# A change to a kernel

A Trainium2 kernel in Tile for eight cores. Each change is traced through the code before it is run; then its result is given, and at the end why.

## The reference

~~~python
import math
import jax, jax.numpy as jnp
from jax import lax
import numpy as np
D_MODEL = 1024
BATCH = 1
SEQ = 256
DEPTH = 1
PLE_DIM = 256
SGU_CHUNK = 128
SGU_GROUPS = 8
SGU_WIDTH = D_MODEL
SGU_GROUP_DIM = SGU_WIDTH // SGU_GROUPS
ATT_HEADS = 16
HEAD_DIM = 64
ATT_WIDTH = ATT_HEADS * HEAD_DIM
MOBA_BLOCK = 256
MOBA_TOPK = 3
Q_CHUNK = 64
REL_BUCKETS = 32
REL_MAX_DIST = 1024
D_FF = 4 * D_MODEL
EPS = 1e-6
SPLITS = (SGU_WIDTH, SGU_WIDTH, ATT_WIDTH, ATT_WIDTH, ATT_WIDTH, D_MODEL, D_MODEL)
IN_COLS = sum(SPLITS)
kernel_name = "hybrid_gmlp_moba_gated_block"
def rms_norm(x, g):
    xf = x.astype(jnp.float32)
    y = xf * lax.rsqrt(jnp.mean(xf * xf, axis=-1, keepdims=True) + EPS)
    return (y * g.astype(jnp.float32)).astype(x.dtype)
def layer_norm(x, g, b):
    xf = x.astype(jnp.float32)
    mu = jnp.mean(xf, axis=-1, keepdims=True)
    xc = xf - mu
    y = xc * lax.rsqrt(jnp.mean(xc * xc, axis=-1, keepdims=True) + EPS)
    return (y * g.astype(jnp.float32) + b.astype(jnp.float32)).astype(x.dtype)
def rel_bucket(dist):
    n = jnp.maximum(dist, 0)
    max_exact = REL_BUCKETS // 2
    nf = jnp.maximum(n, max_exact).astype(jnp.float32)
    large = max_exact + (jnp.log(nf / max_exact) / math.log(REL_MAX_DIST / max_exact)
                         * (REL_BUCKETS - max_exact)).astype(jnp.int32)
    large = jnp.minimum(large, REL_BUCKETS - 1)
    return jnp.where(n < max_exact, n, large)
def sgu_mixer(u, v, w_s, b_s, ln_g, ln_b):
    B, S, _ = u.shape
    nc = S // SGU_CHUNK
    v = layer_norm(v, ln_g, ln_b)
    vg = v.reshape(B, nc, SGU_CHUNK, SGU_GROUPS, SGU_GROUP_DIM)
    causal = jnp.tril(jnp.ones((SGU_CHUNK, SGU_CHUNK), dtype=bool))
    w = jnp.where(causal, w_s, 0).astype(v.dtype)
    mixed = jnp.einsum('gts,bnsgc->bntgc', w, vg) + b_s.T[None, None, :, :, None].astype(v.dtype)
    return u * mixed.reshape(B, S, SGU_WIDTH)
_gather_blocks = jax.vmap(jax.vmap(lambda blocks, idx: blocks[idx]))
def moba_attention(q, k, v, rel_bias):
    B, H, S, dh = q.shape
    nb = S // MOBA_BLOCK
    topk = min(MOBA_TOPK, nb)
    kb = k.reshape(B, H, nb, MOBA_BLOCK, dh)
    vb = v.reshape(B, H, nb, MOBA_BLOCK, dh)
    k_mean = jnp.mean(kb.astype(jnp.float32), axis=3).astype(k.dtype)
    scale = dh ** -0.5
    table = rel_bias.T
    h_idx = jnp.arange(H)[None, :, None, None, None]
    pos_in_block = jnp.arange(MOBA_BLOCK)
    n_chunks = S // Q_CHUNK
    q_chunks = q.reshape(B, H, n_chunks, Q_CHUNK, dh).transpose(2, 0, 1, 3, 4)
    n_sel = topk * MOBA_BLOCK
    def one_chunk(args):
        c, q_c = args
        q_pos = c * Q_CHUNK + jnp.arange(Q_CHUNK)
        own = (c * Q_CHUNK) // MOBA_BLOCK
        gate = jnp.einsum('bhqd,bhnd->bhqn', q_c, k_mean).astype(jnp.float32)
        gate = jnp.where(jnp.arange(nb) < own, gate, -jnp.inf)
        _, sel = lax.top_k(gate, topk)
        sel_valid = sel < own
        k_sel = _gather_blocks(kb, sel)
        v_sel = _gather_blocks(vb, sel)
        s_sel = jnp.einsum('bhqd,bhqkmd->bhqkm', q_c, k_sel).astype(jnp.float32) * scale
        k_pos_sel = sel[..., None] * MOBA_BLOCK + pos_in_block
        dist_sel = q_pos[:, None, None] - k_pos_sel
        s_sel = s_sel + table[h_idx, rel_bucket(dist_sel)].astype(jnp.float32)
        s_sel = jnp.where(sel_valid[..., None], s_sel, -jnp.inf)
        k_own = lax.dynamic_index_in_dim(kb, own, axis=2, keepdims=False)
        v_own = lax.dynamic_index_in_dim(vb, own, axis=2, keepdims=False)
        s_own = jnp.einsum('bhqd,bhmd->bhqm', q_c, k_own).astype(jnp.float32) * scale
        dist_own = q_pos[:, None] - (own * MOBA_BLOCK + pos_in_block)[None, :]
        s_own = s_own + table[:, rel_bucket(dist_own)].astype(jnp.float32)
        s_own = jnp.where(dist_own >= 0, s_own, -jnp.inf)
        s_all = jnp.concatenate([s_sel.reshape(B, H, Q_CHUNK, n_sel), s_own], axis=-1)
        probs = jax.nn.softmax(s_all, axis=-1).astype(v.dtype)
        p_sel = probs[..., :n_sel].reshape(B, H, Q_CHUNK, topk, MOBA_BLOCK)
        p_own = probs[..., n_sel:]
        return (jnp.einsum('bhqkm,bhqkmd->bhqd', p_sel, v_sel)
                + jnp.einsum('bhqm,bhmd->bhqd', p_own, v_own))
    out = lax.map(one_chunk, (jnp.arange(n_chunks), q_chunks))
    return out.transpose(1, 2, 0, 3, 4).reshape(B, H, S, dh)
def setup_float32(seed: int = 0) -> dict:
    key = jax.random.key(0)
    ks = jax.random.split(key, 20)
    f32 = jnp.float32
    nrm = lambda k, shape, s: jax.random.normal(k, shape, f32) * s
    L = DEPTH
    return {
        "x": nrm(ks[0], (BATCH, SEQ, D_MODEL), 1.0),
        "p": nrm(ks[1], (DEPTH, BATCH, SEQ, PLE_DIM), 1.0),
        "norm_mix_g": 1.0 + nrm(ks[2], (L, D_MODEL), 0.05),
        "w_in": nrm(ks[3], (L, D_MODEL, IN_COLS), D_MODEL ** -0.5),
        "w_sgu_spatial": nrm(ks[4], (L, SGU_GROUPS, SGU_CHUNK, SGU_CHUNK), SGU_CHUNK ** -0.5),
        "b_sgu_spatial": 1.0 + nrm(ks[5], (L, SGU_GROUPS, SGU_CHUNK), 0.1),
        "ln_v_g": 1.0 + nrm(ks[6], (L, SGU_WIDTH), 0.05),
        "ln_v_b": nrm(ks[7], (L, SGU_WIDTH), 0.02),
        "rel_bias": nrm(ks[8], (REL_BUCKETS, ATT_HEADS), 0.5),
        "w_out": nrm(ks[9], (L, D_MODEL, D_MODEL), D_MODEL ** -0.5),
        "norm_ffn_g": 1.0 + nrm(ks[10], (L, D_MODEL), 0.05),
        "w_ff1": nrm(ks[11], (L, D_MODEL, D_FF), D_MODEL ** -0.5),
        "w_ff2": nrm(ks[12], (L, D_FF, D_MODEL), D_FF ** -0.5),
        "norm_ple_g": 1.0 + nrm(ks[13], (L, D_MODEL), 0.05),
        "w_ple_gate": nrm(ks[14], (L, D_MODEL, D_MODEL), D_MODEL ** -0.5),
        "w_ple_proj": nrm(ks[15], (L, PLE_DIM, D_MODEL), PLE_DIM ** -0.5),
        "norm_final_g": 1.0 + nrm(ks[16], (D_MODEL,), 0.05),
    }
def reference_float32(x, p, norm_mix_g, w_in, w_sgu_spatial, b_sgu_spatial, ln_v_g, ln_v_b, rel_bias,
              w_out, norm_ffn_g, w_ff1, w_ff2, norm_ple_g, w_ple_gate, w_ple_proj, norm_final_g):
    B, S, _ = x.shape
    offsets = np.cumsum(SPLITS)[:-1].tolist()
    for i in range(DEPTH):
        h = rms_norm(x, norm_mix_g[i])
        proj = h @ w_in[i]
        za_u, za_v, q, k, v_att, g_a, g_b = jnp.split(proj, offsets, axis=-1)
        y_a = sgu_mixer(jax.nn.gelu(za_u), jax.nn.gelu(za_v), w_sgu_spatial[i], b_sgu_spatial[i],
                        ln_v_g[i], ln_v_b[i])
        heads = lambda t: t.reshape(B, S, ATT_HEADS, HEAD_DIM).transpose(0, 2, 1, 3)
        y_b = moba_attention(heads(q), heads(k), heads(v_att), rel_bias)
        y_b = y_b.transpose(0, 2, 1, 3).reshape(B, S, ATT_WIDTH)
        merged = jax.nn.sigmoid(g_a) * y_a + jax.nn.sigmoid(g_b) * y_b
        x = x + merged @ w_out[i]
        h = rms_norm(x, norm_ffn_g[i])
        x = x + jnp.square(jax.nn.relu(h @ w_ff1[i])) @ w_ff2[i]
        gate = jax.nn.sigmoid(rms_norm(x, norm_ple_g[i]) @ w_ple_gate[i])
        x = x + gate * (p[i] @ w_ple_proj[i])
    return rms_norm(x, norm_final_g)
_drawn_inputs = setup_float32
def setup_float32(seed=0):
    import zlib
    import numpy as np
    out = dict(_drawn_inputs(seed))
    spreads = {}
    factors = {'ln_v_g': 4.606, 'ln_v_b': 8.0, 'norm_ple_g': 25.019}
    for name, (base, spread) in spreads.items():
        noise = np.random.default_rng([zlib.crc32(name.encode()), seed]).standard_normal(out[name].shape)
        drawn = base * np.exp(spread * noise) if base else spread * noise
        out[name] = __import__('jax').numpy.asarray(drawn.astype(out[name].dtype))
    for name, factor in factors.items():
        out[name] = (out[name] * factor).astype(out[name].dtype)
    return out
def setup_inputs():
    return {k: jnp.asarray(v).astype(jnp.bfloat16) for k, v in setup_float32(0).items()}
def reference(**inputs):
    out = reference_float32(**{k: v.astype(jnp.float32) for k, v in inputs.items()})
    return jax.tree.map(lambda v: v.astype(jnp.bfloat16), out)
~~~

## The kernel

This version passes the check below.

~~~python
import numpy as np
import ml_dtypes
import concourse.bass as bass
from concourse import mybir
from concourse.replica_groups import get_hbm_peer
BF = mybir.dt.bfloat16
F32 = mybir.dt.float32
ALU = mybir.AluOpType
ACTF = mybir.ActivationFunctionType
AX = mybir.AxisListType
EngineType = mybir.EngineType
G = [list(range(8))]
EPS = 1e-6
NEG = -1e30
CORES = ("core_a", "core_b", "hbm")
def input_shard_spec():
    return {
        "w_sgu_spatial": (None, CORES, None, None),
        "b_sgu_spatial": (None, CORES, None),
        "ln_v_g": (None, CORES),
        "ln_v_b": (None, CORES),
        "rel_bias": (None, CORES),
        "w_out": (None, None, CORES),
        "norm_ffn_g": (None, CORES),
        "w_ff1": (None, None, CORES),
        "w_ff2": (None, CORES, None),
        "w_ple_proj": (None, None, CORES),
    }
def bucket_of(n):
    if n < 16:
        return n
    nf = np.float32(n)
    v = np.log(nf / np.float32(16)) / np.float32(np.log(64.0)) * np.float32(16)
    return min(16 + int(v), 31)
def consts():
    oh = np.zeros((33, 384), np.float32)
    for m in range(384):
        d = 255 - m
        oh[bucket_of(d) if d >= 0 else 32, m] = 1
    return oh
def kernel(tc, ins, outs):
    nc = tc.nc
    out = outs[0]
    oh_d = nc.inline_tensor(consts().astype(ml_dtypes.bfloat16), name="onehot_c")
    with (
        tc.sbuf_pool(name="sb", bufs=1) as sb,
        tc.psum_pool(name="pp", bufs=7) as pp,
        tc.manual_schedule(engines={EngineType.PE, EngineType.Activation, EngineType.DVE, EngineType.SP}),
    ):
        def ps(shape=(128, 512), dt=F32):
            return pp.tile(list(shape), dt, tag="ps", name="ps")
        def bcast(stream, out_ap, in_ap, **kw):
            with tc.collective(replica_groups=G, shared_outs=[out_ap], sems=1, stream=stream) as cc:
                (recv,) = cc.sems
                inc = cc.remote_dma_broadcast_einops(out_ap, in_ap, remote_sem=recv, **kw)
                cc.wait_inc(recv, inc, acquire=[out_ap])
        def swap(stream, outs2, in_ap):
            with tc.collective(replica_groups=G, shared_outs=[outs2], sems=1, stream=stream) as cc:
                (recv,) = cc.sems
                for arm in tc.SwitchCoreId([EngineType.Pool], n=128):
                    peer = get_hbm_peer(arm.pa)
                    for h in range(2):
                        pr = slice(64 * h, 64 * h + 64)
                        cc.remote_dma(outs2[pr, h, :], in_ap[pr, :], remote_sem=recv, pid=peer.peer_pid,
                                      routing_id=peer.peer_routing_id, dma_engine_mask=peer.peer_dma_mask)
                cc.wait_inc(recv, 32, acquire=[outs2])
        def after(dma, *insts):
            for i in insts:
                tc.add_manual_dep(dma.ins, i.ins.name,
                                  mybir.DependencyInfo(mybir.DependencyClass.Sync, mybir.DependencyReason.DATA),
                                  reason="queue order")
        xs = sb.tile([128, 2, 1024], BF, name="xs")
        ident = sb.tile([128, 128], BF, name="ident")
        vec = sb.tile([32, 128], BF, name="vec")
        tab = sb.tile([33, 2], BF, name="tab")
        oh = sb.tile([33, 384], BF, name="oh")
        jrev = sb.tile([128, 128], BF, name="jrev")
        sel = sb.tile([128, 2, 32], BF, name="sel")
        onesq = sb.tile([128, 128], BF, name="onesq")
        ws = sb.tile([128, 128], BF, name="ws")
        vec2 = sb.tile([32, 128], BF, name="vec2")
        rsb = sb.tile([2, 128], BF, name="rsb")
        lb1 = sb.tile([2, 128], BF, name="lb1")
        grp = sb.tile([128, 128], F32, name="grp")
        pf = sb.tile([128, 2, 256], BF, name="pf")
        gf = sb.tile([128, 256], BF, name="gf")
        dum = sb.tile([128, 512], BF, name="dum")
        ones = sb.tile([1, 128], BF, name="ones")
        nc.vector.memset(vec[:], 0.0)
        nc.vector.memset(tab[32:33, :], NEG)
        nc.vector.memset(onesq[:], 1.0)
        nc.gpsimd.affine_select(ident[:], onesq[:], [[-1, 128]], ALU.is_equal, 0.0, base=0, channel_multiplier=1)
        nc.gpsimd.affine_select(jrev[:], onesq[:], [[1, 128]], ALU.is_equal, 0.0, base=-127, channel_multiplier=1)
        nc.vector.memset(dum[:], 0.0)
        nc.vector.memset(vec2[:], 0.0)
        nc.vector.memset(lb1[:], 1.0)
        nc.vector.memset(ones[:], 1.0)
        nc.vector.memset(sel[:], 0.0)
        qk = sb.tile([128, 2, 2, 256], BF, name="qk")
        nc.vector.memset(qk[:], 0.0)
        dps = pp.tile([128, 512], F32, tag="dm", name="dm", bufs=1)
        def warm(n):
            for _ in range(n):
                nc.tensor.matmul(dps[:], dum[:, 0:128], dum[:], start=True, stop=True)
        nh = sb.tile([128, 2], F32, name="nh")
        nc.vector.memset(nh[:], -0.5)
        epst = sb.tile([128, 1], F32, name="epst")
        nc.vector.memset(epst[:], EPS)
        onesf = sb.tile([128, 128], F32, name="onesf")
        nc.gpsimd.memset(onesf[:], 1.0)
        def rsq(name, o, ms, n):
            t = sb.tile([128, n], F32, name=name + "_m")
            nc.vector.tensor_scalar(t[:], ms, EPS, None, ALU.add)
            nc.gpsimd.tensor_tensor(o, t[:], nh[:, 0:n], ALU.pow)
        pid_pe = nc.tensor.partition_id()
        warm(3)
        x0 = ins["x"][0]
        nc.sync.dma_start(out=xs[:, 0, :], in_=x0[0:128, :])
        nc.scalar.dma_start(out=xs[:, 1, :], in_=x0[128:256, :])
        nc.scalar.dma_start(out=vec[0:8, :], in_=ins["norm_mix_g"][0].rearrange("(k p) -> k p", p=128))
        pid = nc.sync.partition_id()
        gl = sb.tile([1, 1], F32, name="gl")
        nc.scalar.activation(gl[:], ones[0:1, 0:1], ACTF.Gelu_apprx_tanh)
        ssq = sb.tile([128, 4], F32, name="ssq")
        junk = sb.tile([128, 1024], BF, name="junk")
        junk2 = sb.tile([128, 1024], BF, name="junk2")
        dg = sb.tile([128, 2, 128], BF, name="dg")
        rx = sb.tile([128, 2], F32, name="rx")
        rxm = sb.tile([128, 2], F32, name="rxm")
        def sumsq(b):
            nc.scalar.activation(junk[:, 0:512], xs[:, b, 0:512], ACTF.Square, scale=1.0 / 32,
                                 accum_out=ssq[:, 2 * b:2 * b + 1])
            nc.vector.scalar_tensor_tensor(junk2[:, 0:512], xs[:, b, 512:1024], 1.0 / 1024, xs[:, b, 512:1024],
                                           ALU.mult, ALU.mult, accum_out=ssq[:, 2 * b + 1:2 * b + 2])
        wsrc = ins["w_in"][0].rearrange("(k p) (s r c) -> s p k r c", p=128, s=7, r=8)
        w = {}
        names = ["u", "v", "q", "k", "va", "ga", "gb"]
        wd = {}
        wpair = ins["w_in"][0].rearrange("(k p) c -> p k c", p=128)
        for nm in ["v", "qk", "va", "u", "ga", "gb"]:
            if nm == "qk":
                w[nm] = sb.tile([128, 8, 256], BF, name="w_" + nm)
                src = wpair[:, :, bass.ds(pid * 128 + (pid & 1) * 896 + 2048, 256)]
            else:
                s = names.index(nm)
                w[nm] = sb.tile([128, 8, 128], BF, name="w_" + nm)
                src = wsrc[s, :, :, bass.ds(pid, 1), :].rearrange("p k r c -> p k (r c)")
            if nm == "u":
                wd[nm] = nc.sync.dma_start(out=w[nm][:, 0:4, :], in_=src[:, 0:4, :])
                for h in range(2):
                    us = u_sb[h:h + 1, :]
                    hank = bass.AP(tensor=us.tensor, offset=us.offset, ap=[list(us.ap[0]), [1, 128], [1, 256]])
                    nc.sync.dma_start(out=hk[:, h, :], in_=hank)
                du2 = nc.sync.dma_start(out=w[nm][:, 4:8, :], in_=src[:, 4:8, :])
            else:
                wd[nm] = nc.sync.dma_start(out=w[nm][:], in_=src)
            if nm == "v":
                nc.sync.dma_start(out=tab[0:32, :], in_=ins["rel_bias"][:, :])
                nc.sync.dma_start(out=oh[:], in_=oh_d[:, :])
            if nm == "qk":
                hk = sb.tile([128, 2, 256], BF, name="hk")
                u_sb = sb.tile([2, 384], BF, name="u_sb")
                tps = [ps((128, 1024), BF) for _ in range(4)]
                vt_ps = ps((128, 1024), BF)
                u_ps = ps()
                def tr(b):
                    for k in range(8):
                        c0 = (k % 2) * 256 + b * 128
                        nc.tensor.transpose(tps[k // 2][:, c0:c0 + 128], xs[:, b, k * 128:(k + 1) * 128], ident[:])
                vT = sb.tile([128, 32], F32, name="vT")
                hT = sb.tile([128, 8, 256], BF, name="hT")
                def ev_dve(q):
                    nc.vector.tensor_tensor(hT[:, 2 * q:2 * q + 2, :],
                                            tps[q][:, 0:512].rearrange("p (k t) -> p k t", k=2),
                                            vT[:, 2 * q:2 * q + 2].unsqueeze(2).to_broadcast((128, 2, 256)), ALU.mult)
                def ev_act(q):
                    for k in (2 * q, 2 * q + 1):
                        c0 = (k % 2) * 256
                        nc.scalar.activation(hT[:, k, :], tps[q][:, c0:c0 + 256], ACTF.Copy, scale=vT[:, k:k + 1])
                tr(0)
                nc.tensor.transpose(vt_ps[:, 0:32], vec[:], ident[0:32, 0:32])
                tr(1)
                nc.tensor.matmul(u_ps[0:2, 0:384], tab[:], oh[:], start=True, stop=True)
                sumsq(0)
                sumsq(1)
                sq2 = ssq[:].rearrange("p (b z) -> p z b", z=2)
                nc.vector.scalar_tensor_tensor(rxm[:], sq2[:, 0, :], EPS, sq2[:, 1, :], ALU.add, ALU.add)
                irx = nc.gpsimd.tensor_tensor(rx[:], rxm[:], nh[:], ALU.pow)
                for dst, src in ((vec2[0:8, :], ins["norm_ple_g"][0].rearrange("(k p) -> k p", p=128)),
                                 (vec2[8:9, :], ins["norm_ffn_g"][:, :]), (vec2[9:10, :], ins["ln_v_g"][:, :]),
                                 (rsb[1:2, :], ins["b_sgu_spatial"][0]), (lb1[0:1, :], ins["ln_v_b"][:, :])):
                    after(nc.gpsimd.dma_start(out=dst, in_=src), irx)
                nc.vector.tensor_copy(vT[:], vt_ps[:, 0:32])
                ev_act(1)
                ev_dve(0)
                ev_dve(2)
                ev_act(3)
                nc.scalar.activation(u_sb[:], u_ps[0:2, 0:384], ACTF.Copy)
                for b in range(2):
                    nc.vector.tensor_scalar(dg[:, b, :], ident[:], rx[:, b:b + 1], None, ALU.mult)
            if nm == "va":
                nc.sync.dma_start(out=ws[:], in_=ins["w_sgu_spatial"][0, 0])
        after(wd["va"], wd["v"])
        after(wd["u"], wd["qk"])
        wo = sb.tile([128, 8, 128], BF, name="wo")
        wf1 = sb.tile([128, 8, 512], BF, name="wf1")
        wf2 = sb.tile([128, 4, 1024], BF, name="wf2")
        wg = sb.tile([128, 8, 1024], BF, name="wg")
        wp = sb.tile([128, 2, 128], BF, name="wp")
        dwo = nc.sync.dma_start(out=wo[:], in_=ins["w_out"][0].rearrange("(p k) n -> p k n", k=8))
        after(dwo, du2)
        nc.sync.dma_start(out=pf[:], in_=ins["p"][0, 0].rearrange("(b p) c -> p b c", p=128))
        f1src = ins["w_ff1"][0].rearrange("(k p) n -> p k n", p=128)
        df1 = [nc.sync.dma_start(out=wf1[:, k0:k1, c0:c0 + 256], in_=f1src[:, k0:k1, c0:c0 + 256])
               for (k0, k1, c0) in ((0, 4, 0), (4, 8, 0), (0, 4, 256))]
        df1.append(nc.sync.dma_start(out=wf1[:, 4:8, 256:512], in_=f1src[:, 4:8, 256:512]))
        dwp = nc.sync.dma_start(out=wp[:], in_=ins["w_ple_proj"][0].rearrange("(p k) n -> p k n", k=2))
        f2src = ins["w_ff2"][0].rearrange("(k p) n -> p k n", p=128)
        df2 = [nc.sync.dma_start(out=wf2[:, 0, 0:512], in_=f2src[:, 0, 0:512])]
        df2 += [nc.sync.dma_start(out=wf2[:, k, c0:c1], in_=f2src[:, k, c0:c1])
               for (k, c0, c1) in ((0, 512, 1024), (1, 0, 1024), (2, 0, 1024), (3, 0, 1024))]
        kord = (0, 2, 4, 6, 1, 3, 5, 7)
        dwg = [nc.sync.dma_start(out=wg[:, h:h + 1, :],
                                 in_=ins["w_ple_gate"][0, h * 128:(h + 1) * 128, :].rearrange("(k p) n -> p k n", p=128))
               for h in kord[0:6]]
        dwg += [nc.sync.dma_start(out=wg[:, h:h + 1, :],
                                  in_=ins["w_ple_gate"][0, h * 128:(h + 1) * 128, :].rearrange("(k p) n -> p k n", p=128))
                for h in kord[6:8]]
        dgf = nc.sync.dma_start(
            out=gf[:],
            in_=ins["norm_final_g"].rearrange("(j c) -> j c", j=4).unsqueeze(1).to_broadcast((4, 32, 256)))
        after(df1[0], wd["ga"])
        def projT(nm, h):
            t = ps()
            for k in range(8):
                nc.tensor.matmul(t[:, 0:256], w[nm][:, k, :], h[:, k, :], start=(k == 0), stop=(k == 7))
            return t
        def projN(nm, h):
            t = ps()
            for b in range(2):
                for k in range(8):
                    nc.tensor.matmul(t[:, b * 128:(b + 1) * 128], h[:, k, b * 128:(b + 1) * 128], w[nm][:, k, :],
                                     start=(k == 0), stop=(k == 7))
            return t
        v_ps = [ps() for _ in range(2)]
        rb_ps = ps()
        vord = (2, 0, 1, 3, 6, 4, 5, 7)
        for k in vord:
            for b in range(2):
                nc.tensor.matmul(v_ps[b][:, 0:128], hT[:, k, b * 128:(b + 1) * 128], w["v"][:, k, :],
                                 start=(k == vord[0]), stop=(k == vord[-1]))
        nc.tensor.matmul(rb_ps[:, 0:256], onesq[:], dg[:].rearrange("p b c -> p (b c)"), start=True, stop=True)
        rb = sb.tile([128, 256], BF, name="rb")
        nc.vector.tensor_copy(rb[:], rb_ps[:, 0:256])
        h2 = sb.tile([128, 8, 256], BF, name="h2")
        def norm_h(q):
            return nc.vector.tensor_tensor(h2[:, 2 * q:2 * q + 2, :], hT[:, 2 * q:2 * q + 2, :],
                                    rb[:].unsqueeze(1).to_broadcast((128, 2, 256)), ALU.mult)
        def projH(half, h):
            t = ps()
            for k in range(8):
                nc.tensor.matmul(t[:, 0:256], w["qk"][:, k, bass.ds(half * 128, 128)], h[:, k, :],
                                 start=(k == 0), stop=(k == 7))
            return t
        par = pid_pe & 1
        snd = sb.tile([128, 256], BF, name="snd")
        t_ps = projH(1 - par, hT)
        norm_h(0)
        ih = norm_h(1)
        norm_h(2)
        isnd = nc.vector.scalar_tensor_tensor(snd[:], t_ps[:, 0:256], 0.125 ** 0.5, rb[:], ALU.mult, ALU.mult)
        swap("qk", qk[:, 1, :, :], snd[:])
        norm_h(3)
        after(du2, ih)
        after(wd["ga"], isnd)
        o_ps = projH(par, h2)
        nc.vector.tensor_scalar(qk[0:64, 0, 0, :], o_ps[0:64, 0:256],
                                0.125 ** 0.5, None, ALU.mult)
        vg = sb.tile([128, 2, 128], F32, name="vg")
        for b in range(2):
            nc.scalar.activation(vg[:, b, :], v_ps[b][:, 0:128], ACTF.Gelu_apprx_tanh, scale=rx[:, b:b + 1])
        ex = sb.tile([1, 1], F32, name="ex")
        nc.scalar.activation(ex[:], vg[0:1, 0, 0:1], ACTF.Exp)
        nc.scalar.activation(qk[64:128, 0, 1, :], o_ps[64:128, 0:256], ACTF.Copy, scale=0.125 ** 0.5)
        wsm = sb.tile([128, 128], BF, name="wsm")
        nc.gpsimd.affine_select(wsm[:], ws[:], [[-1, 128]], ALU.is_ge, 0.0, base=0, channel_multiplier=1)
        st = sb.tile([128, 2, 6], F32, name="st")
        for b in range(2):
            ist = nc.vector.bn_stats(st[:, b, :], vg[:, b, :])
        after(wd["gb"], ist)
        sta = sb.tile([128, 8, 12], F32, name="sta")
        bcast("e0", sta[:], st[:].rearrange("p b c -> p (b c)"), repeat="R p f -> S p R f")
        mx = sb.tile([128, 4], F32, name="mx")
        e = sb.tile([128, 2, 384], BF, name="e")
        den = sb.tile([128, 4], F32, name="den")
        rden = sb.tile([128, 4], F32, name="rden")
        pn = [sb.tile([128, 2, (i + 1) * 128], BF, name=f"pn{i}") for i in range(2)]
        cols = [(0, 128), (128, 384)]
        va_ps = projN("va", h2)
        va = sb.tile([128, 2, 128], BF, name="va")
        nc.scalar.activation(va[:].rearrange("p b c -> p (b c)"), va_ps[:, 0:256], ACTF.Copy, scale=0.5)
        s_pss = [ps() for _ in range(2)]
        def scores(i):
            c0, c1 = cols[i]
            n = c1 - c0
            s_ps = s_pss[i]
            for h in range(2):
                nc.tensor.matmul(s_ps[:, h * n:(h + 1) * n],
                                 qk[:, bass.ds(par, 1), h, i * 128:(i + 1) * 128].rearrange("p o t -> p (o t)"),
                                 qk[:, bass.ds(1 - par, 1), h, 0:n].rearrange("p o t -> p (o t)"),
                                 start=(h == 0), stop=False, skip_group_check=True)
            for h in range(2):
                nc.tensor.matmul(s_ps[:, h * n:(h + 1) * n], jrev[:], hk[:, h, 256 - n:256], start=False, stop=(h == 1),
                                 skip_group_check=True)
            nc.vector.tensor_reduce(mx[:, 2 * i:2 * i + 2], s_ps[:, 0:2 * n].rearrange("p (h n) -> p h n", h=2),
                                    AX.X, ALU.max, negate=True)
        def exps(i, h):
                c0, c1 = cols[i]
                n = c1 - c0
                s_ps = s_pss[i]
                nc.scalar.activation(e[:, h, c0:c1], s_ps[:, h * n:(h + 1) * n], ACTF.Exp,
                                     bias=mx[:, 2 * i + h:2 * i + h + 1], accum_out=den[:, 2 * i + h:2 * i + h + 1])
        scores(0)
        scores(1)
        wt_ps = ps((128, 1024), BF)
        nc.tensor.transpose(wt_ps[:, 0:128], wsm[:], ident[:])
        u_ps2 = projT("u", h2)
        exps(0, 0)
        exps(0, 1)
        exps(1, 0)
        usq = sb.tile([128, 256], F32, name="usq")
        nc.scalar.activation(usq[:], u_ps2[:, 0:256], ACTF.Square)
        exps(1, 1)
        wsT = sb.tile([128, 128], BF, name="wsT")
        nc.vector.tensor_copy(wsT[:], wt_ps[:, 0:128])
        vT2 = sb.tile([128, 32], F32, name="vT2")
        g3h = sb.tile([128, 8], F32, name="g3h")
        mv = sb.tile([128, 2, 2], F32, name="mv")
        for b in range(2):
            nc.vector.bn_aggr(mv[:, b, :], sta[:, :, b * 6:(b + 1) * 6])
        rv = sb.tile([128, 2], F32, name="rv")
        rsq("rv", rv[:], mv[:, :, 1], 2)
        def norm_p(i, hs=(0, 1)):
            c0, c1 = cols[i]
            if 0 in hs:
                nc.vector.reciprocal(rden[:, 2 * i:2 * i + 2], den[:, 2 * i:2 * i + 2])
            for h in hs:
                nc.vector.tensor_scalar(pn[i][:, h, :], e[:, h, c0:c1], rden[:, 2 * i + h:2 * i + h + 1], None, ALU.mult)
        norm_p(0)
        uz = sb.tile([128, 256], F32, name="uz")
        nc.vector.scalar_tensor_tensor(uz[:], usq[:], 1.0 / 0.044715, u_ps2[:, 0:256], ALU.add, ALU.mult)
        vh = sb.tile([128, 2, 128], BF, name="vh")
        for b, eng in ((1, nc.gpsimd), (0, nc.vector)):
            eng.tensor_scalar(vh[:, b, :], vg[:, b, :], mv[:, b, 0:1], rv[:, b:b + 1], ALU.subtract, ALU.mult)
        norm_p(1, (0,))
        p2_ps = ps()
        nc.tensor.matmul(p2_ps[0:1, 128:256], onesq[:, 0:1], wsT[:], start=True, stop=True)
        nc.scalar.activation(rsb[0:1, :], p2_ps[0:1, 128:256], ACTF.Copy)
        vt2_ps = ps((128, 1024), BF)
        nc.tensor.transpose(vt2_ps[:, 0:32], vec2[:], ident[0:32, 0:32])
        nc.scalar.activation(vT2[:], vt2_ps[:, 0:32], ACTF.Copy)
        pT = [sb.tile([128, 2, (i + 1) * 128], BF, name=f"pT{i}") for i in range(2)]
        pT_ps = []
        def trP(i):
            t = ps((128, 1024), BF)
            for h in range(2):
                for z in range(i + 1):
                    c0 = (h * (i + 1) + z) * 128
                    nc.tensor.transpose(t[:, c0:c0 + 128], pn[i][:, h, z * 128:(z + 1) * 128], ident[:])
            pT_ps.append(t)
        def evP(i):
            nc.scalar.activation(pT[i][:].rearrange("p h c -> p (h c)"), pT_ps[i][:, 0:256 * (i + 1)], ACTF.Copy)
        def gates(nm, b, ks=range(8), t=None):
            t = ps() if t is None else t
            for k in ks:
                nc.tensor.matmul(t[:, 0:128], w[nm][:, k, :], h2[:, k, b * 128:(b + 1) * 128], start=(k == 0), stop=(k == 7))
            return t
        ga_ps = [gates("ga", 0)]
        trP(0)
        pb_ps = ps()
        nc.tensor.matmul(pb_ps[:, 0:128], lb1[:], rsb[:], start=True, stop=True)
        m_pss = [ps()]
        def m_mix(b):
            nc.tensor.matmul(m_pss[b][:, 0:128], vh[:, b, :], wsT[:], start=True, stop=True)
        gb_ps = [gates("gb", 0, range(0, 3))]
        m_mix(0)
        gates("gb", 0, range(3, 8), gb_ps[0])
        uth = sb.tile([128, 256], F32, name="uth")
        ta = sb.tile([128, 256], F32, name="ta")
        nc.scalar.activation(ta[:, 0:128], ga_ps[0][:, 0:128], ACTF.Tanh, scale=0.5)
        nc.scalar.activation(uth[:], uz[:], ACTF.Tanh, scale=0.7978845608028654 * 0.044715)
        p2 = sb.tile([128, 128], F32, name="p2")
        nc.scalar.activation(p2[:], pb_ps[:, 0:128], ACTF.Copy)
        evP(0)
        ug = sb.tile([128, 256], F32, name="ug")
        def f_ug(b):
            bc = slice(b * 128, b * 128 + 128)
            nc.vector.scalar_tensor_tensor(ug[:, bc], uth[:, bc], 1.0, u_ps2[:, bc], ALU.add, ALU.mult)
        mm = sb.tile([128, 2, 128], F32, name="mm")
        tgu = sb.tile([128, 256], F32, name="tgu")
        aa = sb.tile([128, 256], F32, name="aa")
        tb = sb.tile([128, 2, 128], F32, name="tb")
        bbm = sb.tile([128, 2, 128], F32, name="bbm")
        mg = [sb.tile([128, 128], BF, name=f"mg{b}") for b in range(2)]
        img = []
        def f_y(b, y_ps):
            for h in range(2):
                yo = y_ps[64 * h:64 * h + 64, 0:128]
                for z in range(b + 1):
                    nc.tensor.matmul(yo, va[:, z, 64 * h:64 * h + 64], pT[b][:, h, z * 128:(z + 1) * 128],
                                     start=(z == 0), stop=(z == b))
        def f_mm(b):
            nc.vector.scalar_tensor_tensor(mm[:, b, :], m_pss[b][:, 0:128], vT2[:, 9:10], p2[:],
                                           ALU.mult, ALU.add)
        def f_tgu(b):
            bc = slice(b * 128, b * 128 + 128)
            nc.vector.scalar_tensor_tensor(tgu[:, bc], ta[:, bc], 1.0, ug[:, bc], ALU.add, ALU.mult)
        def f_tb(b):
            nc.scalar.activation(tb[:, b, :], gb_ps[b][:, 0:128], ACTF.Tanh, scale=0.5)
        def f_aa(b):
            bc = slice(b * 128, b * 128 + 128)
            return nc.vector.scalar_tensor_tensor(aa[:, bc], mm[:, b, :], 0.25, tgu[:, bc], ALU.mult, ALU.mult)
        def f_bbm(b):
            nc.vector.scalar_tensor_tensor(bbm[:, b, :], tb[:, b, :], 1.0, y_ps[b][:, 0:128], ALU.add, ALU.mult)
        def f_mg(b):
            img.append(nc.vector.tensor_tensor(mg[b][:], bbm[:, b, :], aa[:, b * 128:b * 128 + 128], ALU.add))
        y_ps = [ps() for _ in range(2)]
        f_y(0, y_ps[0])
        f_tb(0)
        f_ug(0)
        norm_p(1, (1,))
        f_tgu(0)
        f_mm(0)
        f_bbm(0)
        f_aa(0)
        f_mg(0)
        trP(1)
        evP(1)
        ga_ps.append(gates("ga", 1))
        m_pss.append(ps())
        m_mix(1)
        gb_ps.append(gates("gb", 1))
        f_y(1, y_ps[1])
        nc.scalar.activation(ta[:, 128:256], ga_ps[1][:, 0:128], ACTF.Tanh, scale=0.5)
        f_ug(1)
        f_mm(1)
        f_tgu(1)
        iaa = f_aa(1)
        f_tb(1)
        f_bbm(1)
        f_mg(1)
        after(df1[3], img[0])
        after(dwp, iaa)
        mga = [sb.tile([128, 8, 128], BF, name=f"mga{b}") for b in range(2)]
        for b in range(2):
            bcast(f"e1_{b}", mga[b][:], mg[b][:], repeat="R (a b) f -> S (R a) b f", sizes={"b": 8})
        x1_ps = [ps() for _ in range(2)]
        for b in range(2):
            nc.tensor.matmul(x1_ps[b][:, 0:128], xs[:, b, bass.ds(pid_pe * 128, 128)], ident[:], start=True, stop=False)
        pt_ps = ps((128, 1024), BF)
        for kk in range(2):
            for b in range(2):
                nc.tensor.transpose(pt_ps[:, (2 * kk + b) * 128:(2 * kk + b + 1) * 128],
                                    pf[:, b, :].rearrange("p (c k) -> p k c", k=2)[:, kk, :], ident[:])
        pT2 = sb.tile([128, 2, 256], BF, name="pT2")
        nc.vector.tensor_copy(pT2[:].rearrange("p a b -> p (a b)"), pt_ps[:, 0:512])
        warm(2)
        xr = sb.tile([128, 8, 2, 2, 16], BF, name="xr")
        xg = [sb.tile([128, 128], BF, name=f"xg{b}") for b in range(2)]
        xga = [sb.tile([128, 8, 128], BF, name=f"xga{b}") for b in range(2)]
        ixg = []
        for b in range(2):
            for k in range(8):
                nc.tensor.matmul(x1_ps[b][:, 0:128], wo[:, k, :], mga[b][:, k, :], start=False, stop=(k == 7))
            ixg.append(nc.vector.tensor_scalar(xg[b][:], x1_ps[b][:, 0:128], vT2[:, 8:9], None, ALU.mult))
            nc.scalar.activation(xr[:, :, 0, b, :], x1_ps[b][:, 0:128].rearrange("p (a s) -> p s a", s=8), ACTF.Copy)
            bcast(f"e2_{b}", xga[b][:], xg[b][:], repeat="R p f -> S p R f")
        nc.vector.tensor_scalar(g3h[:], vT2[:, 0:8], 0.5, None, ALU.mult)
        g16 = sb.tile([128, 16], F32, name="g16")
        nc.vector.tensor_reduce(g16[:], ident[:].rearrange("p (r c) -> p c r", c=16), AX.X, ALU.add)
        for b in range(2):
            nc.vector.tensor_copy(sel[:, b, 16 * b:16 * b + 16], g16[:])
        g32 = sb.tile([128, 32], F32, name="g32")
        nc.vector.tensor_reduce(g32[:], ident[:].rearrange("p (r c) -> p c r", c=32), AX.X, ALU.add)
        nc.vector.tensor_scalar(grp[:].rearrange("p (r c) -> p r c", c=32), g32[:].unsqueeze(1).to_broadcast((128, 4, 32)),
                                1.0 / 1024, None, ALU.mult)
        warm(1)
        pj_ps = ps()
        for kk in range(2):
            nc.tensor.matmul(pj_ps[:, 0:256], wp[:, kk, :], pT2[:, kk, :], start=(kk == 0), stop=(kk == 1))
        nc.scalar.activation(xr[:, :, 1, :, :].rearrange("p s b a -> p s (b a)"),
                             pj_ps[:, 0:256].rearrange("p (a s) -> p s a", s=8), ACTF.Copy, scale=0.5)
        after(df2[0], ixg[0])
        after(df2[2], ixg[1])
        chain = [*df2[2:], *dwg]
        for d, e in zip(chain[4:9], (chain[0], chain[1], chain[2], chain[3], chain[4])):
            after(d, e)
        xra = sb.tile([128, 8, 64], BF, name="xra")
        bcast("e2b", xra[:], xr[:].rearrange("p s z b a -> p s (z b a)"), rearrange="R P S F -> S P R F")
        act = sb.tile([128, 4, 2, 128], BF, name="act")
        for b in range(2):
            for g in range(2):
                f = ps()
                for i in range(2):
                    m = 2 * g + i
                    for k in range(8):
                        nc.tensor.matmul(f[:, i * 128:(i + 1) * 128], wf1[:, k, m * 128:(m + 1) * 128], xga[b][:, k, :],
                                         start=(k == 0), stop=(k == 7))
                if (b, g) == (1, 1):
                    sqx = sb.tile([128, 8, 32], BF, name="sqx")
                    nc.vector.tensor_tensor(sqx[:], xra[:, :, 0:32], xra[:, :, 0:32], ALU.mult)
                r = sb.tile([128, 256], F32, name=f"r{b}{g}")
                nc.scalar.activation(r[:], f[:, 0:256], ACTF.Relu)
                nc.vector.tensor_tensor(act[:, 2 * g:2 * g + 2, b, :], r[:].rearrange("p (m t) -> p m t", m=2),
                                        f[:, 0:256].rearrange("p (m t) -> p m t", m=2), ALU.mult)
        r3 = []
        for b in range(2):
            f2 = sb.tile([128, 4, 256], BF, name=f"f2_{b}")
            rr = sb.tile([128, 4, 256], BF, name=f"r3_{b}")
            r3.append(rr)
            for n in range(4):
                f = ps()
                for m in range(4):
                    nc.tensor.matmul(f[:, 0:256], act[:, m, b, :], wf2[:, m, n * 256:(n + 1) * 256],
                                     start=(m == 0), stop=(m == 3))
                if (b, n) == (0, 0):
                    bc_ps = ps()
                    for k in range(8):
                        nc.tensor.matmul(bc_ps[:, 0:32], onesq[:], sqx[:, k, :], start=(k == 0), stop=(k == 7))
                if n % 2 == 0:
                    i2 = nc.vector.tensor_copy(f2[:, n, :], f[:, 0:256])
                    if (b, n) == (1, 2):
                        after(dwg[6], i2)
                else:
                    nc.scalar.activation(f2[:, n, :], f[:, 0:256], ACTF.Copy)
                if (b, n) in ((0, 3), (1, 1), (1, 2), (1, 3)):
                    h = {(0, 3): slice(0, 4), (1, 1): slice(0, 2)}.get((b, n), slice(n, n + 1))
                    bcast(f"e3_{b}{n}", rr[:, h, :], f2[:, h, :], rearrange="R (a S) c d -> S (R a) c d")
                if (b, n) == (0, 0):
                    trow = sb.tile([128, 2, 32], F32, name="trow")
                    nc.vector.tensor_scalar(trow[:, 0, :], bc_ps[:, 0:32], 1.0 / 1024, EPS, ALU.mult, ALU.add)
                    nc.vector.reciprocal(trow[:, 1, :], trow[:, 0, :])
                    x1d = sb.tile([128, 8, 32], BF, name="x1d")
                    nc.vector.tensor_tensor(x1d[:], xra[:, :, 0:32],
                                            trow[:, 0, :].unsqueeze(1).to_broadcast((128, 8, 32)), ALU.mult)
                if (b, n) == (0, 2):
                    r1 = sb.tile([128, 1], F32, name="r1")
                    r1j = sb.tile([128, 32], F32, name="r1j")
                    nc.vector.scalar_tensor_tensor(r1j[:], trow[:, 1, :], 1.0, g32[:], ALU.mult, ALU.mult,
                                                   accum_out=r1[:])
                    rg = sb.tile([128, 8, 32], F32, name="rg")
                    nc.vector.tensor_tensor(rg[:], g3h[:].unsqueeze(2).to_broadcast((128, 8, 32)),
                                            trow[:, 1, :].unsqueeze(1).to_broadcast((128, 8, 32)), ALU.mult)
        warm(2)
        fT_ps = ps()
        ff_ps = ps()
        def red_t(b, k):
            nc.tensor.matmul(fT_ps[:, k * 32:(k + 1) * 32], r3[b][:, k // 2, (k % 2) * 128:(k % 2) * 128 + 128],
                             sel[:, b, :], start=(b == 0 and k == 0), stop=False, skip_group_check=True)
        def red_n(b, j):
            nc.tensor.matmul(ff_ps[32 * j:32 * j + 32, 0:256], sel[:, b, :], r3[b][:, j, :],
                             start=(b == 0), stop=(b == 1), skip_group_check=True)
        def regroup(t, src, c, only):
            for R in range(8):
                j = R // 2
                c0 = (R % 2) * 128
                nc.tensor.matmul(t[32 * j:32 * j + 32, c0:c0 + 128], src[:, R, c:c + 32], ident[:],
                                 start=only, stop=only, skip_group_check=True)
        for k in range(8):
            red_t(0, k)
        for j in range(4):
            red_n(0, j)
        nc.tensor.matmul(fT_ps[:, 0:256], ident[:], x1d[:].rearrange("p k t -> p (k t)"), start=False, stop=False,
                         skip_group_check=True)
        regroup(ff_ps, x1d, 0, False)
        for k in range(8):
            red_t(1, k)
        for j in range(4):
            red_n(1, j)
        pjr_ps = ps()
        regroup(pjr_ps, xra, 32, True)
        x2T = sb.tile([128, 8, 32], BF, name="x2T")
        nc.vector.tensor_tensor(x2T[:].rearrange("p k t -> p (k t)"), fT_ps[:, 0:256],
                                rg[:].rearrange("p k t -> p (k t)"), ALU.mult)
        x2b = sb.tile([128, 256], BF, name="x2b")
        s2 = sb.tile([128, 1], F32, name="s2")
        nc.scalar.activation(junk2[:, 0:256], ff_ps[:, 0:256], ACTF.Square, scale=r1, accum_out=s2[:])
        pj = sb.tile([128, 256], BF, name="pj")
        nc.scalar.activation(pj[:], pjr_ps[:, 0:256], ACTF.Copy)
        nc.scalar.activation(x2b[:], ff_ps[:, 0:256], ACTF.Copy, scale=r1)
        g_ps = ps()
        for i, k in enumerate(kord):
            if i == 2:
                sp2 = ps()
                nc.tensor.matmul(sp2[:, 0:1], grp[:], s2[:], start=True, stop=True)
            for j in range(4):
                nc.tensor.matmul(g_ps[32 * j:32 * j + 32, 0:256], x2T[:, k, :],
                                 wg[:, k, j * 256:(j + 1) * 256], start=(k == 0), stop=(k == 7), skip_group_check=True)
        rs3 = sb.tile([128, 1], F32, name="rs3")
        rsq("rs3", rs3[:], sp2[:, 0:1], 1)
        px = sb.tile([128, 256], BF, name="px")
        nc.vector.tensor_tensor(px[:], x2b[:], pj[:], ALU.add)
        tg = sb.tile([128, 256], BF, name="tg")
        nc.scalar.activation(tg[:], g_ps[:, 0:256], ACTF.Tanh, scale=rs3[:])
        nc.scalar.preload_act_table_set("natural_log_exp_and_others")
        gp = sb.tile([128, 256], BF, name="gp")
        nc.vector.tensor_tensor(gp[:], tg[:], pj[:], ALU.mult)
        x3 = sb.tile([128, 256], BF, name="x3")
        nc.vector.tensor_tensor(x3[:], gp[:], px[:], ALU.add)
        s3 = sb.tile([128, 1], F32, name="s3")
        nc.vector.scalar_tensor_tensor(junk[:, 0:256], x3[:], 1.0, x3[:], ALU.mult, ALU.mult, accum_out=s3[:])
        x3g = sb.tile([128, 256], F32, name="x3g")
        nc.vector.tensor_tensor(x3g[:], x3[:], gf[:], ALU.mult)
        sp3 = ps()
        nc.tensor.matmul(sp3[:, 0:1], grp[:], s3[:], start=True, stop=True)
        ln3 = sb.tile([128, 1], F32, name="ln3")
        nc.scalar.activation(ln3[:], sp3[:, 0:1], ACTF.Ln, bias=epst[:])
        rs4 = sb.tile([128, 1], F32, name="rs4")
        nc.scalar.activation(rs4[:], ln3[:], ACTF.Exp, scale=-0.5)
        o = sb.tile([128, 256], BF, name="o")
        nc.vector.tensor_scalar(o[:], x3g[:], rs4[:], None, ALU.mult)
        oa = sb.tile([128, 8, 256], BF, name="oa")
        for j in range(4):
            sl = slice(32 * j, 32 * j + 32)
            bcast(f"e4_{j}", oa[sl, :, :], o[sl, :], repeat="R p f -> S p R f")
            (nc.sync, nc.scalar, nc.sync, nc.gpsimd)[j].dma_start(
                out=out[0][:, j * 256:(j + 1) * 256].rearrange("(t r) c -> t r c", r=8), in_=oa[sl, :, :])
~~~

## The check

Each version is built for the chip and then run in the instruction-level simulator with its race detector on. The run must end, and the outputs must be finite and agree with the reference within bounds. A version can fail by a data race, a semaphore race, a deadlock, NaN or inf, wrong values, a read of memory that it has not written, or a refusal by the build. The simulator fills memory that was never written with NaN and refuses most reads of bytes that still belong to an earlier tile. Tile gives a tile its slot at its first write; tiles of one tag take their slots in the order in which the code first writes them, while other ready work may be reordered; a deadlock over slots is found when the kernel is built.

## Change 1, to the kernel above

~~~diff
--- before.py
+++ after.py
@@ -551,37 +551,35 @@
                     rg = sb.tile([128, 8, 32], F32, name="rg")
                     nc.vector.tensor_tensor(rg[:], g3h[:].unsqueeze(2).to_broadcast((128, 8, 32)),
                                             trow[:, 1, :].unsqueeze(1).to_broadcast((128, 8, 32)), ALU.mult)
-        warm(2)
         fT_ps = ps()
         ff_ps = ps()
         def red_t(b, k):
             nc.tensor.matmul(fT_ps[:, k * 32:(k + 1) * 32], r3[b][:, k // 2, (k % 2) * 128:(k % 2) * 128 + 128],
-                             sel[:, b, :], start=(b == 0 and k == 0), stop=False, skip_group_check=True)
+                             sel[:, b, :], start=False, stop=(b == 1 and k == 7), skip_group_check=True)
         def red_n(b, j):
             nc.tensor.matmul(ff_ps[32 * j:32 * j + 32, 0:256], sel[:, b, :], r3[b][:, j, :],
-                             start=(b == 0), stop=(b == 1), skip_group_check=True)
+                             start=False, stop=(b == 1), skip_group_check=True)
         def regroup(t, src, c, only):
             for R in range(8):
                 j = R // 2
                 c0 = (R % 2) * 128
                 nc.tensor.matmul(t[32 * j:32 * j + 32, c0:c0 + 128], src[:, R, c:c + 32], ident[:],
-                                 start=only, stop=only, skip_group_check=True)
-        for k in range(8):
-            red_t(0, k)
-        for j in range(4):
-            red_n(0, j)
-        nc.tensor.matmul(fT_ps[:, 0:256], ident[:], x1d[:].rearrange("p k t -> p (k t)"), start=False, stop=False,
+                                 start=True, stop=only, skip_group_check=True)
+        nc.tensor.matmul(fT_ps[:, 0:256], ident[:], x1d[:].rearrange("p k t -> p (k t)"), start=True, stop=False,
                          skip_group_check=True)
         regroup(ff_ps, x1d, 0, False)
-        for k in range(8):
-            red_t(1, k)
-        for j in range(4):
-            red_n(1, j)
         pjr_ps = ps()
         regroup(pjr_ps, xra, 32, True)
+        for b in range(2):
+            for j in range(4):
+                red_n(b, j)
+            for k in range(8):
+                red_t(b, k)
         x2T = sb.tile([128, 8, 32], BF, name="x2T")
-        nc.vector.tensor_tensor(x2T[:].rearrange("p k t -> p (k t)"), fT_ps[:, 0:256],
-                                rg[:].rearrange("p k t -> p (k t)"), ALU.mult)
+        for z in range(2):
+            nc.vector.tensor_tensor(x2T[:].rearrange("p (k z) t -> p z k t", z=2)[:, z, :, :],
+                                    fT_ps[:, 0:256].rearrange("p (k z t) -> p z k t", z=2, t=32)[:, z, :, :],
+                                    rg[:].rearrange("p (k z) t -> p z k t", z=2)[:, z, :, :], ALU.mult)
         x2b = sb.tile([128, 256], BF, name="x2b")
         s2 = sb.tile([128, 1], F32, name="s2")
         nc.scalar.activation(junk2[:, 0:256], ff_ps[:, 0:256], ACTF.Square, scale=r1, accum_out=s2[:])
~~~

### Trace

Step 1. Hunks in order.
- `warm(2)` before `fT_ps = ps()` is removed. It wrote `dps`, tag `dm`, with one buffer.
- `red_t`: `start` goes from `(b == 0 and k == 0)` to `False`; `stop` moves to b=1, k=7. Touches the bank of `fT_ps`.
- `red_n`: `start` goes from `(b == 0)` to `False`. Touches the bank of `ff_ps`.
- `regroup`: `start` goes from `only` to `True`. Touches `ff_ps` (only=False) and `pjr_ps` (only=True).
- Order: the `x1d` matmul into `fT_ps`, now with `start=True`, and `regroup(ff_ps, ...)` go first, then `regroup(pjr_ps, ...)`, then the `red_n`/`red_t` loops for b=0 and b=1.
- `x2T` is made by two vector instructions, one for each parity z of k.

Step 2. The removed `warm(2)`. `dps` is only ever written by `warm`, with `start=True`, from `dum`, and nothing reads it. No wait is attached to it that another instruction needs. Only PE activity is lost.

Step 3. Slots of tag `ps` (7 buffers). The old first writes were `fT_ps` (red_t), `ff_ps` (red_n), `pjr_ps`, `g_ps`, `sp2`. The new ones are `fT_ps` (x1d matmul), `ff_ps` (regroup), `pjr_ps` (regroup), `g_ps`, `sp2`. The order is unchanged. The slots they take come from the feed-forward tiles, whose readers are the copies to `f2`. Those need only PE work placed earlier. No cycle arises: the three tiles wait on drained tiles, and nothing draining them waits on `red_n` or `red_t`.

Step 4. Are operands ready when moved up? `x1d` is written at (b,n)=(0,0) from `xra` and `trow`. `xra` is filled by broadcast `e2b`, with its `wait_inc`. Both writes stand earlier in the code than the new first reads. `red_n(0, j)` reads `r3[0]` from `e3_03`, and b=1 reads `r3[1]` from `e3_11`, `e3_12`, `e3_13`, which cover n=0..1, 2, 3. All bytes have a writer.

Step 5. The group in `fT_ps`. First matmul: `fT_ps[:, 0:256]`, `start=True`, 128 partitions, so the bank's bits are cleared in all four quadrants, then set for columns 0..255. Next `red_t(0,0)` writes columns 0:32 with start False: the bit is set, so it adds. `red_t(0,3)` adds at 96:128, `red_t(0,7)` at 224:256, and b=1 adds again. The sum is x1d plus both halves. No other `start=True` reaches that bank before the read. This group is sound.

Step 6. The group in `ff_ps`, run by hand. `regroup(ff_ps, x1d, 0, False)` does `nc.tensor.matmul(t[32 * j:32 * j + 32, c0:c0 + 128], ..., start=True, ...)` with `j = R // 2`, `c0 = (R % 2) * 128`.
- R=0: j=0, c0=0. Clears quadrant 0 of the bank, writes columns 0:128, sets their bits.
- R=1: j=0, c0=128. Same bank, same quadrant 0, again `start=True`.
What does the second start clear? The Trainium skill's PSUM page states that on trn2 `first_mm` clears the bits of the whole 2 KiB bank over the quadrants written, not just the written columns. So at R=1 the bits of columns 0:128 in quadrant 0 go clear; the data stays; then the bits of 128:256 are set.
- R=2 and R=3 do the same to quadrant 1 (partitions 32..63); R=6 and R=7 to quadrant 3 (96..127).
After the regroup every quadrant has columns 0:128 clear with x1d data present, and columns 128:256 set.

Step 7. What do the next writes do with that? `red_n(0, 0)` writes `ff_ps[0:32, 0:256]` with `start=False`. Columns 128:256: bit set, adds to x1d of R=1. Columns 0:128: bit clear, overwrites x1d of R=0 and sets the bit. `red_n(0,1)` through `red_n(0,3)` do the same in their quadrants. `red_n(1, j)` then finds all bits set and adds. So columns 0:128 hold only the feed-forward sum; the x1 term for R=0,2,4,6 is gone. In the version before, the start came from `red_n(0, j)` across all 256 columns, and the regroup ran with start False, so nothing was cleared between.

Step 8. `regroup(pjr_ps, xra, 32, True)`: R=0 then R=1 also clear one another's bits, but nothing is accumulated onto `pjr_ps` afterwards, and the data survives. `pj` is right.

Step 9. Size of the loss. `ff_ps` feeds `x2b` (scale `r1`) and, through Square, `s2`. Losing x1 removes the residual stream from half of the 1024 columns of x2; x is drawn with spread 1, comparable to or greater than the feed-forward term. `s2` is then too small, so `rs3` is too large and shifts the gate; `x3`, `s3` and every output column's final norm shift too. The result stays finite: each overwritten column holds a real product, and `s2` keeps positive sums.

Step 10. The split of `x2T`. For z=0, `x2T` viewed "p (k z) t -> p z k t" gives k=0,2,4,6, shape [128,4,32]. `fT_ps[:, 0:256]` viewed with z=2, t=32 gives column offsets 0, 64, 128, 192; z=1 gives 32, 96, 160, 224. `rg` follows the same index. Together they cover all eight k. One PSUM input and one SBUF input on the Vector engine, output in SBUF: allowed. The `g_ps` matmuls in `kord` read each k after its half is written.

Step 11. Ordering between engines: `fT_ps`, `ff_ps` and `pjr_ps` are separate tiles and so separate banks. Scalar reads of `ff_ps` follow its last `red_n` by a tracked dependency. All matmuls here contract over 128 rows, so no row-tile conflict exists. Nothing here races.

Step 12. Weighing. The one fault found is certain on every schedule, since TensorE writes land in issue order: the odd-R start in `regroup` clears the bits of the even-R columns, and `red_n(0, j)` replaces the x1 term there. No error is raised by the bits themselves, and `skip_group_check=True` is passed. The forecast is finite but wrong values.

Verdict before the run: it gives wrong values (chance of passing: 3 in 100).

### Result

The version gave wrong values.

~~~text
AssertionError: relative error 5.399476e-01 > 2e-2
assert 0.5399476056548792 < 0.02
~~~

## Trying a fix

Steps 6 and 7 found this fault: each odd-R `start=True` in `regroup` clears the bits of its even-R neighbour, and `red_n(0, j)` overwrites the x1 term in half of `ff_ps`. That is the relative error 5.399476e-01 against 2e-2. One start per quadrant is needed, at even R.

~~~diff
--- before.py
+++ after.py
@@ -565,5 +565,5 @@
                 c0 = (R % 2) * 128
                 nc.tensor.matmul(t[32 * j:32 * j + 32, c0:c0 + 128], src[:, R, c:c + 32], ident[:],
-                                 start=True, stop=only, skip_group_check=True)
+                                 start=(R % 2 == 0), stop=only, skip_group_check=True)
         nc.tensor.matmul(fT_ps[:, 0:256], ident[:], x1d[:].rearrange("p k t -> p (k t)"), start=True, stop=False,
                          skip_group_check=True)
~~~

R = 0, 2, 4, 6 each clear one quadrant and write columns 0:128; odd R finds clear bits at 128:256 and overwrites, leaving all 256 columns set. Both passes of `red_n` then add. `pjr_ps` gets the same data. No tile, slot or order changes. The remaining risk is a second fault hidden by the wrong values, such as in the split of `x2T`, whose indices recount correctly, so it weighs little. Chance of passing: 95 in 100.

The patched version passed the check.

The run confirms that one start per quadrant restores the sums in the simulator; the patched version was not run on a chip. The patch cures the fault: matmuls, order and tiles stay as the change set them, and it gives up no overlap. It also takes `start=True` from the odd R of `pjr_ps`, which needed no mending. Starting only where R is even for `ff_ps` alone would do as well.

## Why change 1 failed

The rule is on the PSUM page of the Trainium skill, measured on trn2: `first_mm` clears the written bits of the whole bank in the quadrants it writes, keeps the data and raises no error, so a chip would give wrong sums too. Before the change, `red_n(0, j)` opened each quadrant of `ff_ps` over all 256 columns, and `regroup(ff_ps, x1d, 0, False)` came after it without any start.

The trace in hindsight. Steps 6 and 7 decided it. The counts hold: four quadrants, even R lost, 4 x 128 = 512 of 1024 columns, as Step 9's "half of the 1024 columns" says. The pass of the patched version settles the doubts on slots (Step 3), the `fT_ps` group (Step 5) and the split `x2T` (Step 10) for the simulator. It does not test Step 8 alone, since the patch alters the odd-R starts of `pjr_ps` too; that step rests on the same rule, under which the data survives. Step 9's size of the loss was an estimate; the run gives 0.54.

To carry over. When a change moves `start=True` to matmuls that fill one PSUM bank column slice by column slice, check on trn2 that no matmul with it writes a 32-partition quadrant of that bank between a slice's write there and a later matmul that must add to that slice.
